# A change to a kernel

A Trainium2 kernel in Tile. Each change is traced through the code before it is run; then its result is given, and at the end why.

## The inputs

From the reference program:

~~~python
D_MODEL = 1024
BATCH = 1
SEQ = 4096
DEPTH = 1
DEC_BATCH = 8
DEC_SEQ = 8
PAST_LEN = 4096
PAGE_SIZE = 128
HEAD_DIM = 64
ATTN_HEADS = D_MODEL // 128
KV_HEADS = max(1, ATTN_HEADS // 4)
Q_PER_KV = ATTN_HEADS // KV_HEADS
ATTN_DIM = ATTN_HEADS * HEAD_DIM
KV_DIM = KV_HEADS * HEAD_DIM
WINDOW = 128
ATTN_BLOCK = WINDOW
MEM_HEADS = 4
MEM_DIM = MEM_HEADS * HEAD_DIM
N_MEM = 256
CONV_DIM = D_MODEL - ATTN_DIM - MEM_DIM
CONV_W = 3
CONV_BUF = CONV_W - 1
MIX_DIM = CONV_DIM + ATTN_DIM + MEM_DIM
IN_DIM = 4 * CONV_DIM + 2 * ATTN_DIM + 2 * KV_DIM + 2 * MEM_DIM
RMS_EPS = 1e-6
kernel_name = "hymba_conv_swa_sink_memxattn_step"
_drawn_inputs = setup_inputs
def setup_inputs(seed: int = 0) -> dict:
    key = jax.random.key(seed)
    ks = jax.random.split(key, 20)
    f32 = jnp.float32
    nrm = lambda k, shp, sc: jax.random.normal(k, shp, f32) * sc
    return {
        "x_prompt": nrm(ks[0], (BATCH, SEQ, D_MODEL), 1.0),
        "x_sample": nrm(ks[1], (DEC_BATCH, DEC_SEQ, D_MODEL), 1.0),
        "mem_prompt": nrm(ks[2], (BATCH, N_MEM, D_MODEL), 1.0),
        "cache_win_k": nrm(ks[3], (DEPTH, DEC_BATCH, WINDOW, KV_HEADS, HEAD_DIM), 1.0),
        "cache_win_v": nrm(ks[4], (DEPTH, DEC_BATCH, WINDOW, KV_HEADS, HEAD_DIM), 1.0),
        "state_conv": nrm(ks[5], (DEPTH, DEC_BATCH, CONV_BUF, CONV_DIM), 1.0),
        "cache_mem_k": nrm(ks[6], (DEPTH, DEC_BATCH, N_MEM, MEM_HEADS, HEAD_DIM), 1.0),
        "cache_mem_v": nrm(ks[7], (DEPTH, DEC_BATCH, N_MEM, MEM_HEADS, HEAD_DIM), 1.0),
        "norm_pre": 1.0 + nrm(ks[8], (DEPTH, D_MODEL), 0.05),
        "norm_post": 1.0 + nrm(ks[9], (DEPTH, D_MODEL), 0.05),
        "norm_mem": 1.0 + nrm(ks[10], (DEPTH, D_MODEL), 0.05),
        "w_in": nrm(ks[11], (DEPTH, D_MODEL, IN_DIM), D_MODEL ** -0.5),
        "conv_w": nrm(ks[12], (DEPTH, CONV_W, CONV_DIM), CONV_W ** -0.5),
        "attn_sinks": nrm(ks[13], (DEPTH, ATTN_HEADS), 0.5),
        "w_mem_kv": nrm(ks[14], (DEPTH, D_MODEL, 2 * MEM_DIM), D_MODEL ** -0.5),
        "w_out": nrm(ks[15], (DEPTH, MIX_DIM, D_MODEL), MIX_DIM ** -0.5),
    }
def setup_inputs(seed=0):
    import zlib
    import numpy as np
    out = dict(_drawn_inputs(seed))
    spreads = {}
    factors = {'attn_sinks': 8.0}
    for name, (base, spread) in spreads.items():
        noise = np.random.default_rng([zlib.crc32(name.encode()), seed]).standard_normal(out[name].shape)
        drawn = base * np.exp(spread * noise) if base else spread * noise
        out[name] = jnp.asarray(drawn.astype(out[name].dtype))
    for name, factor in factors.items():
        out[name] = (out[name] * factor).astype(out[name].dtype)
    return out
~~~

## The kernel

This version passes the check below. Parts that the changes do not touch are left out, as marked.

~~~python
from contextlib import ExitStack
import concourse.bass as bass
import concourse.tile as tile
from concourse import mybir
from concourse.masks import make_identity
from concourse._compat import with_exitstack
F32 = mybir.dt.float32
F32R = mybir.dt.float32r
U8 = mybir.dt.uint8
AF = mybir.ActivationFunctionType
ALU = mybir.AluOpType
AX = mybir.AxisListType
P = 128
D = 1024
KT = D // P
KH = KT // 2
HD = 64
NS = 64
NB = 8
NT = 4096 + NS
HW = 260
XR = 320
NBLK = NT // (2 * HW)
CT = 256
NCH = 4096 // CT
# ... lines 26 to 29 left out
NP_ = len(PRODUCTS)
PHASES = (((8, 9), (14, 15), (16, 17), (12, 13)), ((0, 1), (2, 3), (4, 5), (6, 7)), ((10, 11), (18, 19), (20, 21)))
PLAIN_BLOCKS = 2
# ... lines 33 to 35 left out
def hybrid_layer(ctx: ExitStack, tc: tile.TileContext, a: dict):
    nc = tc.nc
    TE, V, S, G, DMA = nc.tensor, nc.vector, nc.scalar, nc.gpsimd, nc.sync
    const = ctx.enter_context(tc.tile_pool(name="const", bufs=1))
    tiny = ctx.enter_context(tc.tile_pool(name="tiny", bufs=3))
# ... lines 41 to 48 left out
    diag = const.tile([P, 2 * HW], F32, name="mix_s")
# ... lines 50 to 57 left out
    wa = ctx.enter_context(tc.tile_pool(name="wa", bufs=3 * NP_))
# ... lines 59 to 64 left out
    hxp = pa.enter_context(tc.tile_pool(name="hx", bufs=4))
# ... lines 66 to 69 left out
    def z_pool(where, name, w=2):
        return where.enter_context(tc.tile_pool(name=name, bufs=1))
# ... lines 72 to 110 left out
    late = []
# ... lines 112 to 130 left out
    def w_split(w, raw):
        copy = S.copy(w[:, 0], raw)
# ... lines 133 to 135 left out
    def w_load(ph, qi, o, queue=DMA):
        pair = PHASES[ph][qi]
        raw = temp(f"wr{ph}_{qi}{o}")[:, :512]
# ... lines 139 to 157 left out
    sums_of = {}
# ... lines 159 to 167 left out
    def x_load(ph, b, o, parts=KH):
# ... lines 169 to 171 left out
        while g < g0 + HW:
            src, off, n = (a["xt0"], g, 320) if g < 320 else (a["xt"][(g - 320) // 384], (g - 320) % 384, 384)
# ... lines 174 to 226 left out
    def rows_product(b):
        acc = rows[b]
# ... lines 229 to 253 left out
        in_turn(V.tensor_tensor(x, x, rb.unsqueeze(1).to_broadcast([P, KH, HW]), op=ALU.mult))
# ... lines 255 to 273 left out
        V.tensor_tensor(lo, src, f(hi), op=ALU.subtract)
# ... lines 275 to 282 left out
    def evict(p, banks, z1, z2):
        c = banks[:, :, :HW]
        h = lambda z, half: z[:, :, half]
        add = lambda dst, other: V.tensor_tensor(dst, c, other, op=ALU.add)
# ... lines 287 to 314 left out
        V.tensor_tensor(lo, z, f(hi), op=ALU.subtract)
# ... lines 316 to 326 left out
        S.activation(th, z, AF.Tanh, scale=0.5)
        V.scalar_tensor_tensor(th, th, 1.0, z, op0=ALU.add, op1=ALU.mult)
# ... lines 329 to 337 left out
        S.activation(th, zg, AF.Tanh, scale=0.5)
        V.scalar_tensor_tensor(zg, th, 1.0, zg, op0=ALU.add, op1=ALU.mult)
    def finish_conv(b, ct, zc, zh, zg, zb):
# ... lines 341 to 344 left out
        V.scalar_tensor_tensor(zg, zb, 0.5, zg, op0=ALU.mult, op1=ALU.mult)
# ... lines 346 to 359 left out
        acc = temp(f"cacc{b}_{ct}")[:, :n]
# ... lines 361 to 398 left out
    steps = [(ph, b, p) for ph in range(3) for b in range(0 if ph else PLAIN_BLOCKS, NBLK) for p in range(NP_)]
# ... lines 400 to 430 left out
    def next_block(ph, b, p):
        nph, nb = (ph, b + 1) if b + 1 < NBLK else (ph + 1, 0)
        load = lambda o: lambda: x_of(nph, nb, o)
# ... lines 434 to 456 left out
    raw0, zz, pending, h0, kept = {}, {}, {}, {}, {}
# ... lines 458 to 469 left out
    def first_fill(o, q, raw=None):
# ... lines 471 to 496 left out
    def plain_jobs(b, s):
# ... lines 498 to 501 left out
        sums = lambda q, k: [lambda: first_sums(q, k)]
# ... lines 503 to 560 left out
    in_order.enter_context(tc.manual_schedule(engines={mybir.EngineType.PE, mybir.EngineType.DVE, mybir.EngineType.SP,
                                                       mybir.EngineType.Activation, mybir.EngineType.Pool}))
    x_of(0, 0, "B11", 2)
    first_w("A21")
    S.mul(tiny.tile([P, 8], F32, tag="mx", name="table"), mhalf, 1.0)
# ... lines 566 to 580 left out
    pending[0] = [*ends[:2], *z_rows(1, 0), *ends[2:]]
    ends = finish(0, 1, zz[1], 0)
    pending[1], pending[2] = ends[:3], ends[3:]
    pending[3] = [lambda: first_sums(3, 1), lambda: first_fills(3, "S4")]
# ... lines 585 to 587 left out
    third = {}
    def third_start():
# ... lines 590 to 602 left out
        third["pre"] = right.enter_context(tc.tile_pool(name="pre", bufs=1, side="right"))
        parts = [third["pre"].tile([P, 12, P], F32, tag="q", name=f"mparts{i}", bufs=2) for i in range(2)]
# ... lines 605 to 613 left out
        third[k] = xm, wm
# ... lines 615 to 620 left out
        tc.keep_in_program_order(S.activation(t, t, AF.Square, accum_out=mss[:, i : i + 1]))
# ... lines 622 to 625 left out
    def mem_product(k):
        if k == 0:
            third["acc"] = [third["ps"].tile([P, 512], F32, tag="m", name=f"mem_acc{m}") for m in range(2)]
# ... lines 629 to 636 left out
        V.tensor_tensor(wl, wm, f(wh), op=ALU.subtract)
# ... lines 638 to 647 left out
        third["keys"] = third["mem"].tile([P, 512], F32, tag="wm", name="mkeys").rearrange("p (m n) -> p m n", m=2)
        for m in range(2):
            for o, dst, n in ((third["keys"][:, m], "o_memk", 0), (third["mkv"][:, m], "o_memv", 256)):
                V.tensor_scalar(o, third["acc"][m][:, n : n + 256], mss[:, 2 * m : 2 * m + 1], None, op0=ALU.mult)
                store(a[dst][m * P : (m + 1) * P, :], o)
    def mem_keys():
        mk, keys = third["mk"], third["keys"]
# ... lines 655 to 658 left out
        for hh in range(2):
            src = t[hh * 64 : hh * 64 + 64].rearrange("p j m k -> p j (m k)")
# ... lines 661 to 665 left out
    def third_jobs(b, p):
        n = NP_ * (b - 1) + p
        jobs = []
        at = {4 * k // 3: k for k in range(KT)}
# ... lines 670 to 700 left out
        for left, right_, both in chunk.pairs():
# ... lines 702 to 727 left out
    def wo_load(j):
        h, k = divmod(j, KT)
        if 10 <= j < 14:
            if j % 2 == 0:
                third["raw"] = hxp.tile([P, KH, HW], F32, tag="hx", name=f"wor{j}").rearrange("p k n -> p (k n)")
# ... lines 733 to 750 left out
    def gains_load():
        third["gpost"] = wa.tile([P, 2, 512], F32, tag="w", name="gpost").rearrange("p a n -> p (a n)")
        DMA.dma_start(third["gpost"], a["gpost"].partition_broadcast(P))
    def input_projection():
        for i, (ph, b, p) in enumerate(steps):
# ... lines 756 to 787 left out
            if i > 0 and steps[i - 1][0] == 1 and steps[i - 1][1] == NBLK - 1:
                o = PRODUCTS[steps[i - 1][2]][0]
                for q in range(len(PHASES[2])):
                    load, fill = lambda q=q, o=o: next_load(2, q, o), lambda q=q, o=o: next_fill(2, q, o)
# ... lines 792 to 810 left out
            for q in quads:
                w = min(2, len(quads) - q // 2 * 2)
                if q % 2 == 0:
                    if p < 2:
                        zz[b][q // 2][1 - p] = z_tile(w, f"z{ph}_{b}_{q}_{1 - p}")
                    acc = accumulator(i, w, f"c{ph}_{b}_{q}_{p}")
# ... lines 817 to 835 left out
    chunks = {}
    def open_attention():
# ... lines 838 to 842 left out
        ps = {tag: ctx.enter_context(tc.tile_pool(name=f"ps{tag}", bufs=n, space=bass.MemoryType.PSUM))
              for tag, n in (("w", 2), ("x", 1), ("z", 2))}
        vp = ctx.enter_context(tc.tile_pool(name="vp", bufs=4, side="right"))
        yp = ctx.enter_context(tc.tile_pool(name="yp", bufs=2, side="right"))
        wt = att.enter_context(tc.tile_pool(name="wt", bufs=6))
        places = {tag: att.enter_context(tc.tile_pool(name=tag, bufs=1 if tag == "p" else 2)) for tag in ("sm", "p", "yn", "pt", "pv")}
        sums = {tag: att.enter_context(tc.tile_pool(name=tag, bufs=1)) for tag in ("s3", "s4", "sum")}
        bp = {"k": att.enter_context(tc.tile_pool(name="keys", bufs=1)), "vT": att.enter_context(tc.tile_pool(name="vT", bufs=1))}
        mixp = att.enter_context(tc.tile_pool(name="mixp", bufs=1))
        late = att.enter_context(tc.tile_pool(name="late", bufs=1))
# ... lines 853 to 869 left out
    def both_values(o, left, right):
        n = len(left)
        for i in range(n):
            for half, steps in enumerate((left, right)):
                v, p = steps[i]
                cs = slice(64 * half, 64 * half + 64)
                TE.matmul(o[cs], v[:, cs], p, start=i == 0, stop=i == n - 1, tile_position=(0, 64 * half))
    left = []
# ... lines 878 to 880 left out
    class Chunk:
# ... lines 882 to 887 left out
            self.vT = pool.tile([P, CT], F32, tag="vT", name=f"vT{self.c}")
            DMA.dma_start(self.vT, vd[:, self.ts])
        def load_all_keys(self):
            self.kst = third["pre"].tile([P, 4, P + CT], F32R, tag="k", name="kst0")
            G.memset(f(self.kst[:, :, 0:P]), 0.0)
            self.fill_keys(G, self.kst[:, :, P:], NS, CT)
        def fill_keys(self, queue, dst, t0, n):
            for kvh in range(2):
                for half in range(2):
                    src = qd[:, 0, kvh * 64 : kvh * 64 + 64, t0 : t0 + n].rearrange("a p n -> p a n")
# ... lines 898 to 904 left out
        def load_queries(self, i):
            self.q[i] = third["pre"].tile([P, 12, P], F32R, tag="q", name=f"q{self.c}_{i}", bufs=2)
            t = self.t0 + i * P
            heads = lambda part, j: qd[part, j : j + 2, :, t : t + P].rearrange("j (v d) n -> d j v n", v=2)
            for part in range(2):
                for n, (o, j) in enumerate(((0, 1), (4, 3), (8, 5))):
                    half = (n == 2) ^ part
                    dst, src = self.q[i][64 * half : 64 * half + 64, o : o + 4, :].rearrange("p (j v) n -> p j v n", v=2), heads(part, j)
# ... lines 913 to 916 left out
        def load_mix(self):
            if self.c % 2 == 0:
                self.mix = place.rearrange("p a k n -> p (a k n)")[:, : KT * CT].rearrange("p (k n) -> p k n", k=KT)
            else:
                self.mix = mixp.tile([P, KT, CT], F32, tag="mix", name=f"mix{self.c}")
# ... lines 922 to 997 left out
        def window_pair(self, i):
            steps = [[], []]
# ... lines 1000 to 1007 left out
        def band_values(self, i, steps, o, gated=True):
            o = o.rearrange("p a (h q) -> p a h q", h=4)
            for n in range(2):
                for kvh in range(2):
                    cs = slice(64 * kvh, 64 * kvh + 64)
# ... lines 1013 to 1015 left out
            for n in range(2):
                for kvh in range(2):
                    cs, rs = slice(64 * kvh, 64 * kvh + 64), slice(64 - 64 * n, 128 - 64 * n)
# ... lines 1019 to 1026 left out
        def window_unit(self, i, kvh, steps):
# ... lines 1028 to 1031 left out
            for half in range(2):
                s = psum("s", f"ws{b}_{kvh}_{half}") if self.c == 0 else ss[:, half]
                s3 = s.rearrange("p (h k) -> p h k", h=2)
# ... lines 1035 to 1068 left out
        def window_masks(self, b, kvh, t, steps):
# ... lines 1070 to 1073 left out
            if not first:
# ... lines 1075 to 1077 left out
                steps.append((self.vts[i], pv if self.c == 0 else pv.rearrange("p (h q) -> p h q", h=4)))
            G.affine_select(p3, p3, pattern=[[0, 4], [1, P]], compare_op=ALU.is_ge, fill=0.0, base=0, channel_multiplier=-1)
            steps.append((self.vts[i + 1], pt if self.c == 0 else p3))
        def window_scores(self, i):
# ... lines 1082 to 1087 left out
            for kvh, part in ((0, 0), (1, 0), (0, 1), (1, 1)):
                for _, col, bank in sorted(t for t in tasks if t[0] == kvh):
                    r = slice(64 * bank, 64 * bank + 64) if part else slice(0, P)
# ... lines 1091 to 1095 left out
        def window_probabilities(self, i):
            b, w = 2 * self.c + i, self.ws
            self.sms = [work([P, 4, P], "sm", f"sm{b}_{kvh}") for kvh in range(2)]
            for kvh, sm in enumerate(self.sms):
                s4, sm4 = w[kvh].rearrange("p a (h k) -> p a h k", h=2), sm.rearrange("p (a h) k -> p a h k", a=2)
                S.copy(sm4, s4[:, :, :, P : 2 * P])
                V.copy_predicated(sm4, third["wmask"].unsqueeze(1).to_broadcast([P, 2, 2, P]), s4[:, :, :, 0:P])
            dens = [self.window_exps(b, kvh, sm) for kvh, sm in enumerate(self.sms)]
            finish_block(True)
            for kvh, sm in enumerate(self.sms):
# ... lines 1106 to 1118 left out
        def memory_transposes(self, i):
# ... lines 1120 to 1125 left out
            S.copy(self.xp.rearrange("p j a n -> p j (a n)"), tx)
            self.pts = [p.rearrange("p a (h n) -> p a h n", h=2) for p in self.xps]
        def window_turns(self, i):
            b = 2 * self.c + i
            self.steps = [[], []]
# ... lines 1131 to 1134 left out
            for kvh in range(2):
                self.window_masks(b, kvh, tw[:, kvh], self.steps[kvh])
        def products(self, i):
            banks = two_banks("x", f"wo{self.c}_{i}")
            o = banks[:, :, :CT].rearrange("p a (h q) -> p a h q", h=4)
            for n in range(2):
                for kvh in range(2):
                    cs, rs = slice(64 * kvh, 64 * kvh + 64), slice(64 - 64 * n, 128 - 64 * n)
                    v, p3 = self.steps[kvh][n]
                    TE.matmul(o[cs, 1 - n], v[rs, cs], p3[rs, :, 64 - 64 * n : 128 - 64 * n], start=True, stop=False,
                              tile_position=(64 - 64 * n, 64 * kvh))
            for n in range(2):
                for kvh in range(2):
                    cs = slice(64 * kvh, 64 * kvh + 64)
                    v, p3 = self.steps[kvh][n]
                    TE.matmul(o[cs, n], v[:, cs], p3[:, :, 64 * n : 64 * n + 64], start=False, stop=True,
# ... lines 1151 to 1156 left out
        def gates(self, i, banks):
            self.band_gate(i, banks[:, :, :CT].rearrange("p a (h q) -> p a h q", h=4))
            gate = self.mix[:, 2:4, i * P : i * P + P]
            V.tensor_tensor(gate, gate, banks[:, 0, CT:].rearrange("p (j n) -> p j n", j=2), op=ALU.mult)
    def half_load(h):
        c, i = divmod(h, 2)
        if c < NCH:
            if i == 0:
                chunks[c] = Chunk(c)
            keys = [lambda: chunks[c].load_keys(i)] + ([chunks[c].load_values] if i == 0 else [])
            queries = lambda: chunks[c].load_queries(i)
            for fn in (queries, *keys) if c == 2 else (*keys, queries):
                fn()
    def transpose_to(dst, srcs, name):
# ... lines 1171 to 1175 left out
        S.copy(dst, t[: srcs[0][1], :off])
    def sample_tokens():
        zs, lo = third["zs"], work([P, 4, P], "sm", "zs_lo").rearrange("p a n -> p (a n)")[:, : 7 * NS].rearrange("p (a n) -> p a n", n=NS)
        cols = lambda x: x[:, :, :NS].rearrange("j p n -> p j n")
        for part, (q, k, m) in enumerate(((zs[:, 0:4], zs[:, 4:5], zs[:, 10:12]), (lo[:, 0:4], lo[:, 4:5], lo[:, 5:7]))):
            for dst, j0, j1 in ((q, 3, 7), (k, 0, 1), (m, 1, 3)):
                DMA.dma_start(dst, cols(f(qd[part, j0:j1])))
        DMA.dma_start(zs[:, 5], vd[:, :NS])
        DMA.dma_start(zs[:, 6:10], cols(md[4:8]))
        DMA.dma_start(zs[:, 12:14], cols(md[2:4]))
        V.tensor_tensor(zs[:, 0:5], zs[:, 0:5], lo[:, 0:5], op=ALU.add)
        V.tensor_tensor(zs[:, 10:12], zs[:, 10:12], lo[:, 5:7], op=ALU.add)
    def sample_mem(bh):
        zs, nb = third["zs"], NB // 2
        km = [third["pre"].tile([P, 12, P], F32, tag="q", name=f"skm{bh}{j}", bufs=2).rearrange("p a n -> p (a n)")[:, : nb * CT]
# ... lines 1191 to 1193 left out
        p, on, pt = first[:, 0], first[:, 1], second[:, 0]
        qb = second[:, 1].rearrange("p (j b c) -> p j b c", j=2, b=nb)
        vm = place.rearrange("p a k n -> p (a k n)")[:, : KT * CT].rearrange("p (a b n) -> p a b n", a=2, b=nb)
        bs = slice(nb * bh, nb * bh + nb)
# ... lines 1198 to 1200 left out
        G.memset(qb, 0.0)
        for j in range(2):
            for hh in range(2):
                r = slice(hh * 64, hh * 64 + 64)
                G.tensor_copy(qb[r, j, :, (2 * j + hh) * 8 : (2 * j + hh) * 8 + 8],
# ... lines 1206 to 1214 left out
        V.tensor_scalar(nm[:, 0:1], mx[:, 0:1], -SCALE, None, op0=ALU.mult)
        S.activation(p, s, AF.Exp, bias=nm[:, 0:1], scale=SCALE, accum_out=den[:, 0:1])
        V.reciprocal(rd[:, 0:1], den[:, 0:1])
        V.tensor_scalar(p, p, rd[:, 0:1], None, op0=ALU.mult)
# ... lines 1219 to 1228 left out
        S.copy(on, o)
# ... lines 1230 to 1234 left out
        for j in range(2):
            for hh in range(2):
                r = slice(hh * 64, hh * 64 + 64)
                c0 = (2 * j + hh) * 8
                V.scalar_tensor_tensor(mix_s[r, 2 + j, :].rearrange("p (b t) -> p b t", b=NB)[:, bs], t4[r, j, :, c0 : c0 + 8],
                                       0.5, zs[r, 12 + j, :].rearrange("p (b t) -> p b t", b=NB)[:, bs],
                                       op0=ALU.mult, op1=ALU.mult)
        yield
    def sample_window():
        zs = third["zs"]
        keys = third["pre"].tile([P, 4, P + CT], F32, tag="k", name="skc").rearrange("p a n -> p (a n)")
        kc = keys[:, : NB * P].rearrange("p (b k) -> p b k", b=NB)
        qb = keys[:, NB * P :].rearrange("p (b c) -> p b c", b=NB)
        DMA.dma_start(kc, a["cwk"])
        raw = third["pre"].tile([P, 12, P], F32, tag="q", name="smaskf", bufs=2).rearrange("p a n -> p (a n)")[:, : 4 * 192]
        DMA.dma_start(raw, a["smask"].rearrange("p a n -> p (a n)"))
        scol = third["scol"]
        msk = bp["vT"].tile([P, 4 * CT], U8, tag="vT", name="smask")[:, : 4 * 192].rearrange("p (a n) -> p a n", a=4)
        G.memset(qb, 0.0)
        for j in range(4):
            for kvh in range(2):
# ... lines 1256 to 1262 stand in the diff
        DMA.dma_start(vc, a["cwv"])
        vn = vp.tile([P, P], F32, tag="v", name="svn")[:64]
        transpose_to(vn, [(zs[:, 5, :], 64)], "svnt")
        sms = [work([P, 4, P], "sm", f"ssm{half}").rearrange("p a n -> p (a n)")[:, : 2 * 192] for half in range(2)]
        sms = [t.rearrange("p (a n) -> p a n", a=2) for t in sms]
        sm = [sms[i // 2][:, i % 2] for i in range(4)]
        both = []
        for half in range(2):
            s = psum("s", f"sws{half}")
            s3 = s.rearrange("p (h k) -> p h k", h=2)
            both.append(s3)
            for i in range(2):
                pr = 2 * half + i
                for b2 in range(2):
                    tc.keep_in_program_order(TE.matmul(s3[b2 * 64 : b2 * 64 + 64, i, 0:P], qb[:, 2 * pr + b2, :], kc[:, 2 * pr + b2, :],
                                                       start=True, stop=True, tile_position=(0, 64 * b2)))
        for half, s3 in enumerate(both):
            for i in range(2):
                pr = 2 * half + i
                tc.keep_in_program_order(TE.matmul(s3[:, i, P:192], qb[:, 2 * pr : 2 * pr + 2, :].rearrange("p b c -> p (b c)"),
                                                   zs[:, 4, :], start=True, stop=True))
            S.copy(sms[half], s3[:, :, 0:192])
        mx = tiny.tile([P, 4], F32, tag="mx", name="swmx")
        for half in range(2):
            V.copy_predicated(sms[half], msk[:, 2 * half : 2 * half + 2], third["negs"][:, :, 0:1].to_broadcast([P, 2, 192]))
            V.tensor_reduce(mx[:, 2 * half : 2 * half + 2], sms[half], axis=AX.X, op=ALU.max)
        nm = tiny.tile([P, 4], F32, tag="nm", name="swnm")
        V.tensor_scalar(nm, mx, -SCALE, scol[:, 1:2], op0=ALU.mult, op1=ALU.min)
        es = tiny.tile([P, 4], F32, tag="es", name="swes")
        S.activation(es, nm, AF.Exp, bias=scol[:, 0:1])
# ... lines 1293 to 1295 left out
        V.tensor_tensor(den, den, es, op=ALU.add)
        rd = tiny.tile([P, 4], F32, tag="rd", name="swrd")
        V.reciprocal(rd, den)
        for i in range(4):
            V.tensor_scalar(sm[i], sm[i], rd[:, i : i + 1], None, op0=ALU.mult)
# ... lines 1301 to 1313 left out
        for j in range(4):
            for kvh in range(2):
                r = slice(kvh * 64, kvh * 64 + 64)
                c0 = (kvh * 4 + j) * 8
                V.scalar_tensor_tensor(mix_s[r, 4 + j, :].rearrange("p (b t) -> p b t", b=NB), o3[r, :, c0 : c0 + 8], 0.5,
                                       zs[r, 6 + j, :].rearrange("p (b t) -> p b t", b=NB), op0=ALU.mult, op1=ALU.mult)
        tc.keep_in_program_order(DMA.dma_start(a["o_kn"], zs[:, 4:6, :]))
        tc.keep_in_program_order(DMA.dma_start(a["o_kc"], a["cwk_nat"]))
        tc.keep_in_program_order(DMA.dma_start(a["o_vc"], a["cwv_nat"]))
        yield
    class Block:
        def __init__(self, b):
            self.b, self.m = b, NS if b == 32 else P
# ... lines 1327 to 1333 stand in the diff
        def split(self):
            parts = lambda n: wa.tile([P, 2, 512], F32R, tag="w", name=n).rearrange("p a (b n) -> p (a b) n", n=P)
            b = self.b
            if b == 32:
                both = mixp.tile([P, KT, CT], F32R, tag="mix", name="mh_s")
                hi, plus = both[:, :, :P], both[:, 0:2, P:]
                raw = sums["sum"].tile([P, 512], F32, tag="sum", name="sum_s")[:, : 2 * NS].rearrange("p (a n) -> p a n", a=2)
                G.tensor_tensor(raw, mix_s[:, 0:2], mix_s[:, 2:4], op=ALU.add)
                for h, src in ((hi, mix_s), (plus, raw)):
                    S.copy(h[:, :, 0:NS], src)
                    V.tensor_tensor(h[:, :, NS:P], src, f(h[:, :, 0:NS]), op=ALU.subtract)
                own = [hi[:, k] for k in range(KT)]
# ... lines 1346 to 1350 left out
            src = chunks[b // 2].mix[:, :, (b % 2) * P : (b % 2) * P + P]
            hi, lo = parts(f"mh{b}"), parts(f"ml{b}")
            S.copy(hi, src)
            V.tensor_tensor(lo, src, f(hi), op=ALU.subtract)
            self.hl = [hi, lo]
        def run(self, starts):
# ... lines 1357 to 1360 left out
            for p in range(2):
                cs = slice(512 * p, 512 * p + 512)
                acc = psum("z", f"y{b}_{p}")
                for k in range(KT):
                    starts.get((p, k), lambda: None)()
                    if m < P:
                        l, w = self.terms[p][k]
                        for r in range(2):
                            TE.matmul(acc, l, w[:, r], start=k + r == 0, stop=k + r == KT)
# ... lines 1370 to 1372 left out
                    for i, (l, r) in enumerate(((0, 0), (1, 0), (0, 1))):
                        TE.matmul(acc, self.hl[l][:, k], wo[k][p][:, r], start=k + i == 0, stop=k + i == KT + 1)
                if m < P:
                    S.copy(yn[:m, cs], acc[m : 2 * m])
                    V.tensor_tensor(acc[:m], acc[:m], yn[:m, cs], op=ALU.add)
                V.tensor_tensor(yn[:m, cs], acc[:m], gpost[:m, cs], op=ALU.mult)
                S.activation(acc[:m], acc[:m], AF.Square, scale=float(D) ** -0.5, accum_out=st[:m, p : p + 1])
            self.factor(st)
            left.append(lambda queued: self.finish(yn, st, dst, queued))
        def factor(self, st, p=1):
            m = self.m
            V.tensor_scalar(st[:m, 3:4], st[:m, 0:1], st[:m, p : p + 1], EPS, op0=ALU.add, op1=ALU.add)
            G.tensor_tensor(st[:m, 3:4], st[:m, 3:4], mhalf[:m, 0:1], op=ALU.pow)
        def finish(self, yn, st, dst, queued, last=False):
            m = self.m
            for cs in (slice(0, 512), slice(512, D)) if last else (slice(0, D),):
                x = V.scalar_tensor_tensor(self.xr[:m, cs], yn[:m, cs], st[:m, 3:4], self.xr[:m, cs], op0=ALU.mult, op1=ALU.add)
                if queued:
                    tc.keep_in_program_order(x)
                DMA.dma_start(dst[:, cs], self.xr[:m, cs])
    class Pair:
        def __init__(self, c):
            self.c = c
        def parts(self, name):
# ... lines 1397 to 1404 stand in the diff
            self.a11, self.a22 = t[:, :, 0:2], t[:, :, 2:4]
            self.lows(self.a22, self.mix(slice(0, 2), 1))
            self.lows(self.a11, self.mix(slice(2, 4), 0))
        def sums_of(self, raw, t, *terms):
            raw = raw[:, : t.shape[2] * P].rearrange("p (b n) -> p b n", n=P)
            n = t.shape[2] // len(terms)
            for i, (x, y, op) in enumerate(terms):
                G.tensor_tensor(raw[:, n * i : n * i + n], x, y, op=op)
            self.lows(t, raw)
        def row_sums(self):
            t = self.parts("pr")
            self.rows = [t[:, :, 0:2], t[:, :, 2:4]]
            raw = sums["sum"].tile([P, 512], F32, tag="sum", name=f"sum{self.c}")
# ... lines 1418 to 1427 stand in the diff
            self.sums_of(self.y[1][:, 512:], t, (self.mix(slice(0, 4), 1), self.mix(slice(0, 4), 0), ALU.subtract))
        def load(self):
            self.blocks = [Block(2 * self.c + n) for n in range(2)]
            self.w = [None, None]
            for b in self.blocks:
                b.load()
        def run(self, starts, sample=lambda: None):
            c, last = self.c, self.c == NCH - 1
            t, at = third["wt"], [0]
            b11, b22 = [wo[2 + k][0] for k in range(2)], [wo[k][1] for k in range(2)]
            y = self.y = [work([P, D], "yn", f"yn{c}_{n}") for n in range(2)]
            st = [tiny.tile([P, 4], F32, tag="ms", name=f"yst{c}_{n}") for n in range(2)]
            left_, right_ = slice(0, 512), slice(512, D)
            s3, s4 = (sums[tag].tile([P, 512], F32, tag=tag, name=f"{tag}_{c}") for tag in ("s3", "s4"))
            def product(acc, a, ws, new, cs=left_):
                for k, w in enumerate(ws):
                    if cs.start == 0:
                        starts.get(at[0], lambda: None)()
                        at[0] += 1
                    for i, (l, r) in enumerate(((0, 0), (1, 0), (0, 1))):
                        first = new and k + i == 0
                        TE.matmul(acc, a[:, l, k], w[:, r, cs], start=first, stop=k == len(ws) - 1 and i == 2, skip_group_check=not new)
            def square(n, p, src, junk):
# ... lines 1451 to 1464 stand in the diff
            plain = lambda col, ks: [wo[k][col] for k in ks]
            c12, c21 = psum("z", f"y{c}_c12"), psum("z", f"y{c}_c21")
# ... lines 1467 to 1489 stand in the diff
            if not last:
                c22 = psum("z", f"y{c}_c22")
                product(c22, self.down[0], t["T6"], True)
                product(c22, self.w[1], plain(1, range(4, 8)), False)
                added(1, 1, c22, y[1][:, right_], s4)
                ends(1)
                return
            finish_block()
            sample()
            for p in range(2):
                cs = slice(256 * p, 256 * p + 256)
                c22 = psum("z", f"y{c}_c22_{p}")[:, :256]
                product(c22, self.down[0], t["T6"], True, cs)
                product(c22, self.w[1], plain(1, range(4, 8)), False, cs)
                half = slice(512 + 256 * p, 768 + 256 * p)
                V.tensor_tensor(y[1][:, half], c22, y[1][:, half], op=ALU.add)
                square(1, 1 + p, y[1][:, half], s4[:, cs])
                if p == 0:
                    V.tensor_tensor(st[1][:, 0:1], st[1][:, 0:1], st[1][:, 1:2], op=ALU.add)
                else:
                    self.blocks[1].factor(st[1], 2)
                (V if p else G).tensor_tensor(y[1][:, half], y[1][:, half], gpost[:, half], op=ALU.mult)
# ... lines 1512 to 1515 left out
    def weight_raws(i, o, k):
        x, y = {"T1": ((2, 0), (0, 1)), "T3": ((2, 1), (0, 1)), "T4": ((0, 0), (2, 0)), "T6": ((2, 0), (2, 1)), "T7": ((0, 0), (0, 1))}[o]
        if i % 2:
            raw = sums["sum"].tile([P, 512], F32, tag="sum", name=f"wsum{o}{k}"), third["zs"].rearrange("p a n -> p (a n)")[:, :512]
        else:
            raw = [sums[tag].tile([P, 512], F32, tag=tag, name=f"w{tag}{o}{k}") for tag in ("s3", "s4")]
        raws_of[o, k] = raw
        for r, (kk, h) in zip(raw, (x, y)):
            DMA.dma_start(r, a["w_out"][kk + k][:, 512 * h : 512 * h + 512])
    def weight_sum(o, k):
        t = wt.tile([P, 2, 512], F32R, tag="w", name=f"wt{o}{k}")
        x, y = raws_of.pop((o, k))
        tc.keep_in_program_order(V.tensor_tensor(x, x, y, op=ALU.subtract if o in ("T3", "T4") else ALU.add))
        if o == "T7":
            tc.keep_in_program_order(S.mul(t[:, 0], x, -1.0))
            V.scalar_tensor_tensor(t[:, 1], x, -1.0, f(t[:, 0]), op0=ALU.mult, op1=ALU.subtract)
        else:
            tc.keep_in_program_order(S.copy(t[:, 0], x))
            V.tensor_tensor(t[:, 1], x, f(t[:, 0]), op=ALU.subtract)
# ... lines 1535 to 1544 left out
    pairs = {c: Pair(c) for c in range(PLAIN_PAIRS, NCH)}
# ... lines 1546 to 1548 left out
    chunks[1].load_mix()
    half_load(3)
    blocks[0].load()
    blocks[1].load()
    gpost = third["gpost"]
    def first_half(h):
        c, i = divmod(h, 2)
        before = (chunks[(h - 1) // 2], (h - 1) % 2) if 2 < h <= 2 * NCH else None
        if before:
            before[0].memory_transposes(before[1])
        if c < NCH:
            chunks[c].window_scores(i)
# ... lines 1561 to 1564 left out
        if c < NCH:
            chunks[c].window_probabilities(i)
        if before and not soon:
            before[0].gates(before[1], banks)
        if i == 0 and 1 < c < NCH:
            chunks[c].load_mix()
    def memory_half(h):
        c, i = divmod(h, 2)
        if c < NCH:
            chunks[c].memory_scores(i)
    def second_half(h):
        c, i = divmod(h, 2)
        if c < NCH:
            if i == 0:
                chunks[c].values(chunks[c - 1].vts[2])
            chunks[c].window_turns(i)
            half_load(h + 2)
            if i == 0:
# ... lines 1583 to 1595 stand in the diff
        at(n, lambda h=h: first_half(h))
    for h, n in second_at.items():
        at(n, lambda h=h: second_half(h))
    for h, n in memory_at.items():
        at(n, lambda h=h: memory_half(h))
    for i in range(2 * PLAIN_PAIRS - 1):
        at(max(16 * i, first_at.get(i + 2, 0) + 2), lambda i=i: blocks[i + 1].split())
    for i in range(10):
        o, k = ("T7", "T6", "T3", "T4", "T1")[i // 2], i % 2
        at(2 + 8 * i, lambda i=i, o=o, k=k: weight_raws(i, o, k))
        at(16 + 8 * i, lambda o=o, k=k: weight_sum(o, k))
    for k in range(2):
        at(32 * PLAIN_PAIRS - 12 + 2 * k, lambda k=k: weight_load("T7", k))
        at(32 * PLAIN_PAIRS - 3 + k, lambda k=k: weight_load("T6", k))
    for c, p in pairs.items():
# ... lines 1611 to 1620 stand in the diff
    def starts_of(n0, n):
        return {e: lambda now=now: [fn() for fn in now] for e in range(n) if (now := what.get(n0 + e))}
    def run(i):
        if i + 2 < len(blocks):
# ... lines 1625 to 1652 stand in the diff
            for stage in stages:
                for _ in stage:
                    pass
            sampled.split()
            sampled.run({})
            finish_block()
        p.run(starts_of(start_of(c), 30), sample)
    finish_block()
    att.close()
_OUTS = {
    "o_yp": (4096, 1024), "o_ys": (64, 1024), "o_memk": (256, 256), "o_memv": (256, 256),
    "o_convp": (2, 128, 2), "o_convs": (2, 128, 8, 2), "o_kp": (128, 128), "o_vp": (128, 128),
    "o_kn": (128, 2, 64), "o_kc": (8, 120 * 128), "o_vc": (8, 120 * 128),
}
def _layout(np, i):
# ... lines 1668 to 1695 left out
    o["gpost"] = i["norm_post"][0]
# ... lines 1697 to 1717 left out
    return {k_: np.ascontiguousarray(v_) for k_, v_ in o.items()}
def kernel(**inputs):
# ... lines 1720 to 1724 left out
    lay = _layout(_np, {k: _np.asarray(v) for k, v in inputs.items()})
    nc = _bacc.Bacc("TRN2", target_bir_lowering=False, num_devices=1)
    arrays, args = {}, {}
    for name, arr in lay.items():
        arrays[f"in_{name}"] = arr
        args[name] = nc.dram_tensor(f"in_{name}", arr.shape, _mybir.dt.from_np(arr.dtype), kind="ExternalInput").ap()
    for name, shape in _OUTS.items():
# ... lines 1732 to 1741 left out
    return (
        g["o_yp"].reshape(1, 4096, 1024),
        g["o_ys"].reshape(8, 8, 1024),
        g["o_kp"].T.reshape(1, 1, 128, 2, 64).copy(),
        g["o_vp"].T.reshape(1, 1, 128, 2, 64).copy(),
        g["o_convp"].transpose(2, 0, 1).reshape(1, 1, 2, 256).copy(),
# ... lines 1748 to 1751 left out
        g["o_convs"].transpose(2, 3, 0, 1).reshape(1, 8, 2, 256).copy(),
    )
~~~

## The check

Each version is built for the chip and then run in the instruction-level simulator with its race detector on. The run must end, and the outputs must be finite and agree with the reference within bounds. A version can fail by a data race, a semaphore race, a deadlock, NaN or inf, wrong values, a read of memory that it has not written, or a refusal by the build. The simulator fills memory that was never written with NaN and refuses most reads of bytes that still belong to an earlier tile. Tile gives a tile its slot at its first write; tiles of one tag take their slots in the order in which the code first writes them, while other ready work may be reordered; a deadlock over slots is found when the kernel is built.

## Change 1, to the kernel above

~~~diff
--- before.py
+++ after.py
@@ -1256,7 +1256,8 @@
                 r = slice(kvh * 64, kvh * 64 + 64)
                 c0 = (kvh * 4 + j) * 8
                 G.tensor_copy(qb[r, :, c0 : c0 + 8], zs[r, j, :].rearrange("p (b t) -> p b t", b=NB))
-        G.tensor_copy(msk, raw.rearrange("p (a n) -> p a n", a=4))
+        for i in range(2):
+            S.copy(msk[:, 2 * i : 2 * i + 2], raw[:, 384 * i : 384 * i + 384].rearrange("p (a n) -> p a n", a=2))
         tc.keep_in_program_order(V.tensor_scalar(scol[:, 1:2], scol[:, 0:1], -1.0, None, op0=ALU.mult))
         yield
         vc = bp["k"].tile([P, 4, CT], F32, tag="k", name="svc").rearrange("p a n -> p (a n)").rearrange("p (b k) -> p b k", b=NB)
@@ -1327,7 +1328,7 @@
         def load(self):
             b, m = self.b, self.m
             if b == 32:
-                self.xr = wa.tile([P, 2, 512], F32, tag="w", name="xr32").rearrange("p a n -> p (a n)")
+                self.xr = third["pre"].tile([P, 12, P], F32, tag="q", name="xr32", bufs=2)[:, :8].rearrange("p a n -> p (a n)")
             else:
                 self.xr = yp.tile([P, D], F32, tag="xr", name=f"xr{b}")
             DMA.dma_start(self.xr[:m], a["x_s"] if b == 32 else a["x_p"][b * P : (b + 1) * P, :])
@@ -1397,8 +1398,10 @@
             return wa.tile([P, 2, 512], F32R, tag="w", name=f"{name}{self.c}").rearrange("p a (b n) -> p a b n", n=P)
         def mix(self, ks, n):
             return chunks[self.c].mix[:, ks, n * P : n * P + P]
-        def lows(self, t, src):
-            S.copy(t[:, 0], src)
+        def lows(self, t, src, pinned=False):
+            copy = S.copy(t[:, 0], src)
+            if pinned:
+                tc.keep_in_program_order(copy)
             return V.tensor_tensor(t[:, 1], src, f(t[:, 0]), op=ALU.subtract)
         def plain_parts(self):
             t = self.parts("pa")
@@ -1418,10 +1421,10 @@
             self.sums_of(raw, t, *((self.mix(slice(2, 4), n), self.mix(slice(0, 2), n), ALU.add) for n in range(2)))
         def window_parts(self, n):
             t = self.w[n] = self.parts(f"pw{n}_")
-            tc.keep_in_program_order(self.lows(t, self.mix(slice(4, 8), n)))
+            tc.keep_in_program_order(self.lows(t, self.mix(slice(4, 8), n), True))
         def diagonal_sum(self):
             self.diagonal = self.parts("pd")[:, :, 0:2]
-            self.sums_of(self.y[0][:, 512:], self.diagonal, (self.mix(slice(2, 4), 0), self.mix(slice(0, 2), 1), ALU.add))
+            self.sums_of(sums["sum"].tile([P, 512], F32, tag="sum", name=f"diag{self.c}"), self.diagonal, (self.mix(slice(2, 4), 0), self.mix(slice(0, 2), 1), ALU.add))
         def column_differences(self):
             t = self.parts("pc")
             self.down = [t[:, :, 2:4], t[:, :, 0:2]]
@@ -1451,14 +1454,17 @@
                 S.activation(junk, src, AF.Square, scale=float(D) ** -0.5, accum_out=st[n][:, p : p + 1])
             def done(n, p, acc):
                 cs = (left_, right_)[p]
-                V.tensor_tensor(y[n][:, cs], acc, gpost[:, cs], op=ALU.mult)
-                square(n, p, acc, acc)
+                S.copy(y[n][:, cs], acc)
+            def squared(n, p):
+                cs = (left_, right_)[p]
+                square(n, p, y[n][:, cs], s4)
+                V.tensor_tensor(y[n][:, cs], y[n][:, cs], gpost[:, cs], op=ALU.mult)
             def added(n, p, acc, s, junk, cs=None):
                 cs = cs or (left_, right_)[p]
                 V.tensor_tensor(y[n][:, cs], acc, s, op=ALU.add)
                 square(n, p, y[n][:, cs], junk)
                 self.blocks[n].factor(st[n])
-                G.tensor_tensor(y[n][:, cs], y[n][:, cs], gpost[:, cs], op=ALU.mult)
+                (V if n else G).tensor_tensor(y[n][:, cs], y[n][:, cs], gpost[:, cs], op=ALU.mult)
             def ends(n):
                 b = self.blocks[n]
                 left.append(lambda queued: b.finish(y[n], st[n], a["o_yp"][b.b * P : (b.b + 1) * P, :], queued, last and n == 1))
@@ -1467,23 +1473,22 @@
             product(c12, self.a11, t["T3"], True)
             S.copy(s3, c12)
             product(c21, self.a22, t["T4"], True)
-            S.copy(s4, c21)
+            V.tensor_tensor(s4, s3, c21, op=ALU.add)
             product(c12, self.rows[0], b22, False)
-            less = sums["sum"].tile([P, 512], F32, tag="sum", name=f"less{c}")
-            V.tensor_tensor(less, s3, c12, op=ALU.subtract)
-            G.tensor_tensor(y[0][:, left_], less, s4, op=ALU.add)
+            tc.keep_in_program_order(V.tensor_tensor(y[0][:, left_], s4, c12, op=ALU.subtract))
             product(c21, self.rows[1], b11, False)
-            V.tensor_tensor(s4, s4, c21, op=ALU.subtract)
-            G.tensor_tensor(s3, s3, s4, op=ALU.add)
+            tc.keep_in_program_order(V.tensor_tensor(s3, s4, c21, op=ALU.subtract))
             product(c12, self.w[0], plain(1, range(4, 8)), False)
             done(0, 1, c12)
             product(c21, self.w[1], plain(0, (4, 5)), False)
+            squared(0, 1)
             c11 = psum("z", f"y{c}_c11")
             product(c11, self.diagonal, t["T1"], True)
             V.tensor_tensor(y[1][:, right_], s3, c11, op=ALU.add)
             product(c21, self.w[1][:, :, 2:4], plain(0, (6, 7)), False)
             done(1, 0, c21)
             product(c11, self.down[1], t["T7"], False)
+            squared(1, 0)
             product(c11, self.w[0], plain(0, range(4, 8)), False)
             added(0, 0, c11, y[0][:, left_], s4)
             ends(0)
@@ -1583,13 +1588,17 @@
                 t = two_banks("w", f"vtp{c}")[:, 0].rearrange("p (a n) -> p a n", a=4)
                 for n in range(2):
                     TE.transpose(t[:, n], chunks[c].vT[:, n * P : n * P + P], ident)
-                for n in range(2):
-                    S.mul(chunks[c].vts[1 + n], t[:, n], 0.5)
+                vt_copies = lambda: [S.mul(chunks[c].vts[1 + n], t[:, n], 0.5) for n in range(2)]
+                if h > 9:
+                    pending.append(vt_copies)
+                else:
+                    vt_copies()
     first_at = {2: 4, 3: 20, 4: 34, 5: 48, 6: 62, 7: 76, 8: 89}
-    first_at |= {h: start_of((h - 3) // 2) + 6 + 15 * ((h - 3) % 2) for h in range(9, 2 * NCH + 1)}
-    memory_at = {h: n + (7 if h == 2 else 5) for h, n in first_at.items()}
-    second_at = {h: n + (12 if h == 2 else 9 if h > 9 and h % 2 == 0 else 8) for h, n in first_at.items()}
-    what = {}
+    turn_of = lambda odd, even: {h: start_of((h - 3) // 2) + (odd if h % 2 else even) for h in range(9, 2 * NCH + 1)}
+    memory_at = {h: n + (7 if h == 2 else 5) for h, n in first_at.items()} | turn_of(16, 27)
+    second_at = {h: n + (12 if h == 2 else 8) for h, n in first_at.items()} | turn_of(18, 32)
+    first_at |= turn_of(12, 24)
+    what, pending = {}, []
     def at(n, fn):
         what.setdefault(n, []).append(fn)
     for h, n in first_at.items():
@@ -1611,10 +1620,13 @@
         e = start_of(c)
         at(e - 10, p.plain_parts)
         at(e - 3, p.row_sums)
-        at(e, lambda p=p: (p.window_parts(0), left.pop(0)(True) if len(left) > 1 else None))
-        at(e + 2, lambda p=p: p.window_parts(1))
-        at(e + 4, p.diagonal_sum)
-        at(e + 8, p.column_differences)
+        at(e, lambda: left.pop(0)(True) if len(left) > 1 else None)
+        at(e + 4, lambda p=p: p.window_parts(0))
+        at(e + 5, lambda: pending.pop()() if pending else None)
+        at(e + 6, lambda: left.pop(0)(True) if left else None)
+        at(e + 7, lambda p=p: p.window_parts(1))
+        at(e + (7 if c == NCH - 1 else 9), p.diagonal_sum)
+        at(e + (8 if c == NCH - 1 else 11), p.column_differences)
         at(start_of(c - 1) + 6, p.load)
         if c == NCH - 1:
             at(e + 4, finish_block)
@@ -1625,28 +1637,22 @@
             blocks[i + 2].load()
         blocks[i].run({divmod(e, 8): fn for e, fn in starts_of(16 * i, 16).items()})
     stages = [sample_mem(0), sample_mem(1), sample_window()]
-    sample_at = {}
-    for i, quarters in enumerate(((10, 12, 13, 14, 15), (15, 17, 19, 20, 22), (6, 11, 13, 15))):
-        for n in quarters:
-            sample_at.setdefault(n, []).append(stages[i])
-    quarter = [0]
-    def late():
-        if quarter[0] == 0:
-            sample_tokens()
-        for stage in sample_at.get(quarter[0], ()):
-            next(stage, None)
-        quarter[0] += 1
+    steps = (((14, 16), (15, 1), (15, 4), (15, 6), (15, 9)), ((15, 6), (15, 14), (15, 16), (15, 18), (15, 21)),
+             ((14, 13), (14, 26), (15, 2), (15, 7)))
+    at(start_of(NCH - 2) + 27, lambda: left.pop(0)(True))
+    at(start_of(NCH - 3) + 9, sample_tokens)
+    for stage, places_ in zip(stages, steps):
+        for c, e in places_:
+            at(start_of(c) + e, lambda stage=stage: next(stage, None))
     turn = ExitStack()
     turn.enter_context(tc.manual_schedule(engines={mybir.EngineType.PE}))
     for i in range(2 * PLAIN_PAIRS):
         run(i)
     TAIL = NCH - 3
     sampled = Block(32)
-    at(start_of(NCH - 1) + 10, sampled.load)
+    at(start_of(NCH - 1) + 17, sampled.load)
+    at(start_of(NCH - 1) + 18, lambda: ctx.enter_context(tc.manual_schedule(engines={mybir.EngineType.PE})))
     for c, p in pairs.items():
-        if c >= TAIL:
-            for e in (9, 11, 16, 18, 24, 26) if c == TAIL else (1, 3, 9, 11, 16, 18, 24, 26) if c < NCH - 1 else (1, 3, 6, 8, 10, 12, 14, 16, 18):
-                at(start_of(c) + e, late)
         if c == TAIL:
             turn.close()
         def sample():
~~~

### Trace

1. Hunks in order.
   - `sample_window`: the mask cast moves from one G copy to two S copies, 384 columns each, into `msk` (U8).
   - `Block.load`: `xr32` moves from `wa` tag "w" to `third["pre"]` tag "q" (2 slots).
   - `lows`/`window_parts`: the S copy is pinned.
   - `diagonal_sum`: scratch moves from `y[0][:, 512:]` to a tile of tag "sum".
   - `done` is split into `done` and `squared`; `added` uses V for n=1.
   - `run`: `s4` now holds s3+c21, and `less` is gone.
   - `second_half`: `vt_copies` is deferred through `pending`.
   - `first_at`, `memory_at` and `second_at` get new offsets.
   - Pair preparations move: windows to e+4 and e+7, diagonal to e+9 (7 for the last pair), columns to e+11 (8).
   - The sample stages get explicit places, and PE becomes manually ordered from pair 15, position 18.

2. Mask cast. `raw` is 4*192 = 768 columns. The trips cover 0:384 into rows 0:2 and 384:768 into rows 2:4, each [P,2,192]. All 768 bytes per partition are covered before `copy_predicated` reads them. Source and target are both SBUF, where ScalarE may read and write.

3. Arithmetic of `run`. Before: y0 left = (s3−c12')+s4 with s4 = c21, and s3 = s3+(s4−c21'). Now s4 = s3+c21, y0 left = s4−c12', s3 = s4−c21'. The two agree algebraically. Each V operation has one PSUM input, within the PSUM limit that the Trainium skill gives for VectorE.

4. Is `s4` overwritten too soon as junk? `square(n, p, y[n][:, cs], s4)` for (0,1) is written after `V.tensor_tensor(s3, s4, c21, ...)`, the last read of the sum. Tile tracks that WAR. Later, `added(0, 0, c11, y[0][:, left_], s4)` has s = y0 left, and s4 is only junk again. `squared` reads y on S, then V scales it in place, also tracked. The sums of squares that `squared` and `added` take still land in columns 0 and 1.

5. Are PSUM banks released? `c11` needs one of two "z" banks while c12 and c21 hold both. c12's last reader is now `S.copy(y[n][:, cs], acc)` in `done(0,1)`, written before `c11`. c21's is `done(1,0)`, before c22. No backward wait arises.

6. Product positions: T3 0-1, T4 2-3, rows 4-5 and 6-7, w0 8-11, w1 12-13, diagonal 14-15, w1 16-17, down 18-19, w0 20-23, down 24-25, w1 26-29. So w[0] (prepared at 4) is used at 8, w[1] (7) at 12, the diagonal (9) at 14, columns (11) at 18. For pair 15, 7 and 8 are also early enough.

7. `y` slots. y{c}_0 and y{c}_1 take the two "yn" slots. The first write of y{c}_0 comes after position 5, the first of y{c}_1 at 11 (column scratch). Who finishes the older tiles? `ends(0)` is queued after 23, and `first_half` at 24 calls `finish_block(True)`. `ends(1)` is left, and the new pop at e+6 takes it before 11. If two remain, e takes one. For pair 15, `finish_block` at e+4 precedes columns at 8. Pair 14 has no window probabilities at 24 (h=32), so the explicit pop at 27 finds `ends(0)`, queued after 23. It cannot pop an empty list.

8. Tag "sum", one slot: `sum{c}` is written at e−3 and read by the row lows then; `diag{c}` follows at e+9 (or 7). `less` no longer sits between. The scratch width is 256 of 512, fully written by the G sum.

9. Half-chunk order. Odd halves run 12, 16, 18; even halves 24, 27, 32, which is position 2 of the next pair. Scores, memory, turns, next scores keep the old relative order (6, 11, 14, 21, 26, 30). Chunk c's gates are issued at start(c−1)+12 and +24; `plain_parts` at +20 reads the first half's gate and ungated rows 0:2 of the second, and `row_sums` at +27 reads both. Reloading the same-parity mix at start(c−2)+24 follows the last reads at +11.

10. Deferred value copies. h=10 appends at start(4)+2 if `start_of(3)` is the first pair; the pop is at start(4)+5. A middle one, h=20, gives pair 9; the last, h=30, gives start(14)+2 and +5. Products needing `vts` come in `first_half(h+1)` at +12. The "w" PSUM tile `t` waits three positions, with no other "w" user scheduled between. The lambda binds per-call locals.

11. Names: `pending` and `steps` rebind earlier names of the outer function. The earlier uses belong to the input projection, which must run before attention reads its results. `late` the function has no remaining caller.

12. "q" slots at the end: q30, q31, smaskf, skm00, skm01, skm10, skm11, xr32. smaskf at (14,13) takes q30's slot, last read by memory half 30 at (13,27). skm00 at (14,16) needs q31, read by memory half 31, registered earlier in the list at the same position. skm01 needs smaskf, read by the S copies at 13. The second pair at (15,6) follows the first scores at (15,1). xr32 at (15,17) follows sample_mem(1)'s stages at 14 and 16. `[:, :8]` gives 8*128 = 1024 contiguous columns.

13. Sample stage overlap. sample_mem(1) stage 0 at (15,6) now precedes sample_mem(0) stage 4 at (15,9). It writes `qb` (in `second`) and probably `vm`. Stage 4 appears to need `on`, which lies in `first`, and the fourth stage of batch 0 is registered before at the same position. The tags of `first` and `second` and the exact yields are left out. `place` for `vm` is free at (14,16), since pair 14 reads its mix until 11. `second` at (14,16) now precedes the turns at 18, where previously the turns were at 14; whether they share a tag is not printed.

14. PE manual order from (15,18): later PE work in program order is mem(1) stages 3 and 4, the sample block, then c22. Each needs only earlier results, and both "z" banks have been drained by then.

15. Weighing. No printed line gives a certain fault. The riskiest accesses are the q-slot hand-off to `xr32`, closed by the stages at 14 and 16, and the column scratch in y[1], closed by the pop at e+6. A slot cycle through the unprinted tags of `first` and `second` remains possible. The forecast is a pass.

Verdict before the run: it passes the check (chance of passing: 73 in 100).

### Result

The version passed the check.

## Why change 1 passed

A near version deadlocked:

~~~text
DeadlockException: Deadlock detected!
Tile xr7_13121 (needed by I-13122, InstDMACopy from kernel.py::1333) is waiting for a slot of tag 'xr' of pool 'yp' (bufs=2); all of that tag's slots are held by xr5_12696, xr6_13119.
Tile yn3_1_13517 (needed by I-13603, InstTensorTensor from kernel.py::1479) is waiting for a slot of tag 'yn' of pool 'yn' (bufs=2); all of that tag's slots are held by yn3_0_13516, yn5_13252.
Tile q5_1_13794 (needed by I-13795, InstDMACopy from kernel.py::914) is waiting for a slot of tag 'q' of pool 'pre' (bufs=2); all of that tag's slots are held by q4_1_13327, q5_0_13558.
[cut]
~~~

From that version to this one (the hunks that bear on the fault; 10 others are left out):

~~~diff
--- before.py
+++ after.py
@@ -1471,15 +1474,13 @@
             S.copy(s3, c12)
             product(c21, self.a22, t["T4"], True)
-            S.copy(s4, c21)
+            V.tensor_tensor(s4, s3, c21, op=ALU.add)
             product(c12, self.rows[0], b22, False)
-            less = sums["sum"].tile([P, 512], F32, tag="sum", name=f"less{c}")
-            tc.keep_in_program_order(V.tensor_tensor(less, s3, c12, op=ALU.subtract))
-            G.tensor_tensor(y[0][:, left_], less, s4, op=ALU.add)
+            tc.keep_in_program_order(V.tensor_tensor(y[0][:, left_], s4, c12, op=ALU.subtract))
             product(c21, self.rows[1], b11, False)
-            tc.keep_in_program_order(V.tensor_tensor(y[1][:, left_], s4, c21, op=ALU.subtract))
-            G.tensor_tensor(s3, s3, y[1][:, left_], op=ALU.add)
+            tc.keep_in_program_order(V.tensor_tensor(s3, s4, c21, op=ALU.subtract))
             product(c12, self.w[0], plain(1, range(4, 8)), False)
             done(0, 1, c12)
             product(c21, self.w[1], plain(0, (4, 5)), False)
+            squared(0, 1)
             c11 = psum("z", f"y{c}_c11")
             product(c11, self.diagonal, t["T1"], True)
@@ -1616,9 +1621,11 @@
         at(e - 10, p.plain_parts)
         at(e - 3, p.row_sums)
-        at(e, lambda p=p: (p.window_parts(0), left.pop(0)(True) if len(left) > 1 else None))
-        at(e + 3, lambda p=p: p.window_parts(1))
-        at(e + 8, lambda: left.pop(0)(True) if left else None)
-        at(e + 9, p.diagonal_sum)
-        at(e + 11, p.column_differences)
+        at(e, lambda: left.pop(0)(True) if len(left) > 1 else None)
+        at(e + 4, lambda p=p: p.window_parts(0))
+        at(e + 5, lambda: pending.pop()() if pending else None)
+        at(e + 6, lambda: left.pop(0)(True) if left else None)
+        at(e + 7, lambda p=p: p.window_parts(1))
+        at(e + (7 if c == NCH - 1 else 9), p.diagonal_sum)
+        at(e + (8 if c == NCH - 1 else 11), p.column_differences)
         at(start_of(c - 1) + 6, p.load)
         if c == NCH - 1:
~~~

The fragile place is the `yn` tag, whose two slots are both taken by each pair. At pair 3, `yn5` of plain block 5 still holds one until its finish, popped from `left`, has read it.

In the near version the first write of `yn3_1` was `tc.keep_in_program_order(V.tensor_tensor(y[1][:, left_], s4, c21, op=ALU.subtract))`, after the row product at positions 6 and 7. The pop that finishes block 5 stood at `e + 8`, and a popped finish is itself kept in program order on VectorE. The pinned subtract thus waited for a slot that only a later VectorE instruction could free. The message shows it: `yn3_1_13517` waits at I-13603 while `yn3_0_13516` and `yn5_13252` hold the slots. `xr7` waits because block 5's output DMA has not run, so `xr5` stays held. The `q5_1` wait is likely a consequence.

The passing version pops at `e + 6` and writes the difference into `s3`, so `yn3_1` is first written by the column scratch at `e + 11`. The deciding rule is in the code and the message: a slot cannot wait on an instruction pinned behind the waiter. In the kernel before the change, the odd `first_half` at `e + 6` called `finish_block(True)` before columns at `e + 8`. Either alteration alone was not run.

On a chip. No chip run of this version is shown, and a pass in the simulator leaves that open.

The trace in hindsight. The forecast was right. Step 7 decided it: "the new pop at e+6 takes it before 11" puts the pop before the first write of y{c}_1. The near version's pop at `e + 8` also stood before 11, but its first write of that tile, the subtract after position 7, stood before the pop.

Step 14 is false: "later PE work in program order is mem(1) stages 3 and 4, the sample block, then c22". The products of `t["T7"]` at positions 18 and 19, and of `self.w[0]` at 20 to 23, also follow, because the callback at 18 runs before that position's matmuls. The `sample_mem(1)` stage at 18, the earlier of the two that step 14 names, is issued before the manual order begins, since its callback is registered ahead of the one that enters it.

Steps 12 and 13 rested on left-out yields and tags for the sample stages; step 11 rested on the unprinted call of the input projection. The pass settles the doubt about a slot cycle through `first` and `second`.

To carry over. When the first write of a slot-limited tile or the finish of its previous holder moves, and both are pinned on one engine, check that the finish is still issued before that write, for the first pair as well as later ones.
